# A change to a kernel

A Trainium2 kernel in raw Bass. Each change is traced through the code before it is run; then its result is given, and at the end why.

## The inputs

From the reference program:

~~~python
D_MODEL = 1024
BATCH = 1
SEQ = 256
DEPTH = 2
CHUNK = 64
N_A_LAYERS = DEPTH // 2
N_B_LAYERS = DEPTH - N_A_LAYERS
EPS = 1e-6
MA_HEADS = 8
MA_QK = 64
MA_V = D_MODEL // MA_HEADS
MA_CONV = 4
MA_QK_COLS = 2 * MA_HEADS * MA_QK
MA_PROJ = MA_QK_COLS + 2 * D_MODEL + 2 * MA_HEADS
SB_HEADS = 16
SB_DIM = D_MODEL // SB_HEADS
SB_BLOCK = 128
PEER_HEADS = 8
PEER_NKEYS = 128
PEER_EXPERTS = PEER_NKEYS * PEER_NKEYS
PEER_QDIM = 256
PEER_TOPK = 16
PEER_BLOCK = 128
PLE_DIM = 256
N_MIXERS = 2
D_FF = 2816
FFN_HALF = 0.5
MLA_HEADS = 16
MLA_Q_RANK = 512
MLA_KV_RANK = 256
MLA_NOPE = 64
MLA_ROPE = 32
MLA_V = 64
ROPE_THETA = 10000.0
FOX_HEADS = 16
FOX_HEAD_DIM = 64
Q_BLOCK = 128
N_MLA_LAYERS = (DEPTH + N_MIXERS - 1) // N_MIXERS
N_FOX_LAYERS = DEPTH // N_MIXERS
_drawn_inputs = setup_inputs
def setup_inputs(seed=0):
    out = dict(first_inputs(seed))
    for name, value in second_inputs(seed + 1).items():
        if name != "x":
            out[name + "_2"] = value
    return out
def setup_inputs(seed=0):
    import zlib
    import numpy as np
    out = dict(_drawn_inputs(seed))
    spreads = {}
    factors = {'ada_b': 3.315,
     'norm_mix_g': 6.409,
     'norm_ffn_g': 4.495,
     'ma_hnorm_g': 7.991,
     'kv_ada_b': 8.0,
     'kv_norm_g': 8.0,
     'k_norm_g': 8.0,
     'sb_q_norm_g': 8.0,
     'mla_g_q_lat_2': 3.612,
     'mla_g_qn_2': 3.76,
     'mla_g_kn_2': 3.477,
     'fox_g_qn_2': 3.949,
     'fox_g_kn_2': 3.056,
     'g_ple_2': 5.648}
    for name, (base, spread) in spreads.items():
        noise = np.random.default_rng([zlib.crc32(name.encode()), seed]).standard_normal(out[name].shape)
        drawn = base * np.exp(spread * noise) if base else spread * noise
        out[name] = __import__('jax').numpy.asarray(drawn.astype(out[name].dtype))
    for name, factor in factors.items():
        out[name] = (out[name] * factor).astype(out[name].dtype)
    return out
~~~

## The kernel

This version passes the check below. Parts that the changes do not touch are left out, as marked.

~~~python
import math
from contextlib import ExitStack
import numpy as np
import concourse.bass as bass
from concourse import mybir
F32 = mybir.dt.float32
F32R = mybir.dt.float32r
I32 = mybir.dt.int32
U32 = mybir.dt.uint32
ALU = mybir.AluOpType
ACT = mybir.ActivationFunctionType
AX = mybir.AxisListType
P = 128
# ... lines 14 to 17 left out
TW = 512
# ... lines 19 to 22 left out
SH, SD = 16, 64
# ... lines 24 to 31 left out
HG = 4
# ... lines 33 to 40 left out
def build(nc, d):
    ctx = ExitStack()
    with ctx:
        def sb(name, shape, dt=F32):
            return ctx.enter_context(nc.sbuf_tensor("sb_" + name, shape, dt))
        def sem(name):
            return ctx.enter_context(nc.semaphore(name))
        X = sb("x", [P, NT, D])
        H = sb("h", [P, NT, D])
# ... lines 50 to 52 left out
        XTF = nc.alloc_sbuf_tensor_at("sb_xT_whole", [P, 2 * KD * S], F32, offset=xt_at)
# ... lines 54 to 60 left out
        WHF = nc.alloc_sbuf_tensor_at("sb_w_hi_whole", [P, RING * UNIT], F32, offset=wh_at)
        GATE0 = WHF[:, 5 * UNIT:6 * UNIT]
        KVMOD = sb("kvmod", [P, 2 * D])
        warm = sb("warm", [P, TW], F32R)
        groups_sum = sb("groups_sum", [P, P])
        own_column = sb("own_column", [P, 32, 32])
        ident = sb("ident", [P, P])
        ones = sb("ones", [P, P])
        after = sb("after", [P, P])
# ... lines 70 to 75 stand in the diff
        ccol = sb("ccol", [P, KD])
        ss = sb("ss", [P, 64])
        rms = sb("rms", [P, 64])
        rs = sb("rs", [P, 64])
        unread = sb("unread", [P, 1])
        small = sb("small", [P, 256])
# ... lines 82 to 96 left out
        PS = ctx.enter_context(nc.psum_tensor("ps", [P, 8, TW], F32))
# ... lines 98 to 133 left out
        def linear(name, kc, tiles, width, out, fetch=None, root=None, soft=False, x=XT, of=None):
# ... lines 135 to 241 left out
        names = ["bank_ready", "bank_free0", "bank_free1", "rms_ready", "h_ready", "sq_ready", "sum_ready", "scaled_ready",
# ... lines 243 to 248 left out
                 "x_added", "chunk_turned", "chunk_hi", "chunk_lo", "root_ready", "rs_ready", "diag_ready", "rs_spread",
                 "row_ready", "gains_turned", "gates_scaled", "hidden_hi", "hidden_ready",
                 "cond_ready", "angles_ready", "sines_ready", "key_roots", "keys_ready", "roped", "decay_ready", "h_in_psum", "top_shifted", "top_exp", "picked",
                 "expert_free", "mix_free", "dots_ready", "gelu_ready", "weights_ready", "list_turned", "listed",
                 "weights_turned", "wide_ready",
# ... lines 254 to 260 stand in the diff
        def counts(st):
            k = st["kind"]
            c = {}
            n = len(st.get("ada", ()))
            if n:
                c = dict(parts_ready=n, whole_ready=n, whole_taken=n)
            c.update(own_counts(st))
            return c
        def own_counts(st):
# ... lines 270 to 272 left out
                c = dict(bank_ready=st["tiles"])
                if st["out"](0, 0)[0] == "residual":
                    c.update(x_added=2 * st["tiles"])
                else:
                    c.update(bank_free0=st["tiles"], bank_free1=st["tiles"])
# ... lines 278 to 286 left out
                c = dict(bank_ready=3 * st["tiles"], turned_taken0=n, turned_taken1=n)
# ... lines 288 to 313 left out
            elif k == "attend":
                n = AH // HG
# ... lines 316 to 374 left out
        def at(st, name, n=0):
# ... lines 376 to 475 left out
        w_kT = XTF[:, 0:2048].rearrange("p (a b) -> p a b", b=S)
# ... lines 477 to 481 left out
        w_qT = WHF[:, 3072:4096].rearrange("p (a b) -> p a b", b=P)
        w_log, w_lost = WHF[:, 0:1024], WHF[:, 1024:2048]
        w_att = [WHF[:, 2048:3072], WHF[:, 4096:5120]]
# ... lines 485 to 494 left out
        def by_block(x, t):
            return x[:, 0:(t + 1) * TW].rearrange("p (h b s) -> p b h s", b=t + 1, s=P)
# ... lines 497 to 513 left out
        def soft_small(g):
            return [small[:, 24 * g + n:24 * g + n + 2 * HG] for n in (0, 8, 16)]
# ... lines 516 to 534 left out
        r_table = [x[:, 0:NT * 2 * ROPE].rearrange("p (c t n) -> p c t n", c=2, t=NT) for x in (groups_sum, after)]
# ... lines 536 to 565 left out
        def lower_part(eng, e, st, q, turn=0):
# ... lines 567 to 569 left out
            e.tensor_tensor(lo, w, hi.bitcast(F32), ALU.subtract).then_inc(lo_ready, 1)
        block = ctx.enter_context(nc.Block())
        @block.sync
        def _(sp):
# ... lines 574 to 598 left out
            def load_gains(st):
# ... lines 600 to 605 left out
                for name in ("k_norm_g", "sb_q_norm_g"):
                    for c in range(2):
                        sp.dma_start(w_gains[row:row + 1, c * SD:(c + 1) * SD], d[name].unsqueeze(0)
# ... lines 609 to 614 left out
                for row, name in enumerate(("fox_g_qn", "fox_g_kn", "mla_g_qn", "mla_g_kn")):
                    sp.dma_start(w_head_gains[row:row + 1, :], d[name][0:64].unsqueeze(0)).then_inc(gains_loaded, 16)
# ... lines 617 to 660 left out
            sp.wait_ge(stored, 16)
        @block.gpsimd
        def _(pool):
            pool.memset(ident[:, :], 0.0)
            pool.memset(ones[:, :], 1.0)
# ... lines 666 to 672 stand in the diff
            pool.memset(eps_of[:, 0:1], MLA_D * EPS)
            pool.memset(eps_of[:, 1:2], FOX_D * EPS)
            pool.memset(m_v[:, :, :, MV:MV + 1], 1.0)
            pool.iota(iota16[:, :], pattern=[[1, 16]], base=0, channel_multiplier=0,
                      allow_small_or_imprecise_dtypes=True)
            pool.drain()
            for g in range(4):
                pool.memset(groups_sum[32 * g:32 * g + 1, :], 1.0)
                pool.drain()
            pool.affine_select(out=ident[:, :], in_=ident[:, :], compare_op=ALU.not_equal, fill=1.0,
# ... lines 683 to 689 stand in the diff
            pool.affine_select(out=upto[:, :], in_=ones[:, :], compare_op=ALU.is_ge, fill=0.0,
                               base=0, pattern=[[1, P]], channel_multiplier=-1)
            pool.affine_select(out=causal[:, :], in_=causal[:, :], compare_op=ALU.is_ge, fill=-MASKED,
                               base=P, pattern=[[-1, S]], channel_multiplier=1)
            pool.drain().then_inc(consts_ready, 1)
            def own_columns():
                pool.memset(own_column[:, :, :], 0.0)
                pool.drain()
                pool.affine_select(out=own_column[:, :, :], in_=own_column[:, :, :], compare_op=ALU.not_equal, fill=1.0,
# ... lines 699 to 727 left out
            def keys_scaled(st, k, source):
                pool.wait_ge(SEM["key_roots"], at(st, "key_roots", 1))
                for t in range(NT):
                    root = rs[:, t * AH:(t + 1) * AH].unsqueeze(2)
                    for lo, hi, x in source(t):
                        ins = pool.tensor_tensor(k(t)[:, :, lo:hi], x, root.to_broadcast([P, AH, hi - lo]), ALU.mult)
                ins.then_inc(SEM["keys_ready"], 1)
            def mla_in(st):
                keys_scaled(st, lambda t: a_k[:, t, :, :], lambda t: (
                    (0, NOPE, a_kn[:, t, :].rearrange("p (h e) -> p h e", e=NOPE)),
                    (NOPE, MLA_D, r_pe[:, t, :].unsqueeze(1).to_broadcast([P, AH, ROPE]))))
# ... lines 739 to 741 left out
            def queries(st):
                def lower_query(n):
                    pool.wait_ge(SEM["turned_taken0"], at(st, "turned_taken0", n + 1))
                    pool.tensor_tensor(QUERY[1][:, :, n, :], QUERY_RAW[:, :, n, :], QUERY[0][:, :, n, :].bitcast(F32), ALU.subtract
# ... lines 746 to 775 left out
        @block.tensor
        def _(pe):
            mm, tr = nc.tensor.matmul, nc.tensor.transpose
# ... lines 779 to 781 left out
            def keep_warm(products, bank=7):
                for _ in range(products):
                    mm(PS[:, bank, :], warm[:, 0:P], warm[:, :], start=True, stop=True)
# ... lines 785 to 788 left out
            def moving(st, q, turn, lhs, kc, width, halves, free):
                per = kc // 2
                for u in range(per):
# ... lines 792 to 795 left out
                    for t in range(halves):
                        if u == 0 and free is not None:
                            pe.wait_ge(SEM[f"bank_free{t}"], at(st, f"bank_free{t}", q - PAIRS + 1) + free)
                        for k in range(2):
                            for n, (a, b) in enumerate(PASSES):
                                ins = mm(PS[:, st["pairs"][q % PAIRS][t], 0:width], lhs(a, 2 * u + k, t), w[b][:, k, :],
# ... lines 802 to 810 left out
            def spread_roots(st, bank):
                if st["row_of"]:
                    pe.wait_ge(SEM["diag_ready"], at(st["row_of"], "diag_ready", 1))
                    for t in range(NT):
                        ins = mm(PS[:, bank, t * P:(t + 1) * P], ones[:, :], f_diag[:, t, :], start=True, stop=True)
# ... lines 816 to 841 left out
                for j in range(st["tiles"]):
# ... lines 843 to 865 left out
            def product(st, n, u, bank):
# ... lines 867 to 875 left out
                for k in range(2):
                    kk = 2 * u + k
                    g = kk % 4
                    ins = mm(PS[32 * g:32 * g + 32, bank, :], ccol[:, kk:kk + 1].to_broadcast([P, 32]), w[:, k, :],
                             start=kk < 4, stop=kk >= 4)
                ins.then_inc(used_, 1)
            def whole(st, n):
# ... lines 883 to 887 left out
                if c in COLUMNS:
                    for b in range(4):
                        ins = mm(PS[:, spare_pair(st, n)[1], b:b + 1], PARTIAL[0:k, n % 2, b * P:(b + 1) * P],
# ... lines 891 to 893 left out
                mm(PS[:, spare_pair(st, n)[1], :], groups_sum[0:k, c:c + 1].to_broadcast([k, P]), PARTIAL[0:k, n % 2, :],
# ... lines 895 to 908 left out
                for j in range(st["tiles"]):
# ... lines 910 to 1053 left out
            def fox_in(st):
# ... lines 1055 to 1060 left out
                for k in range(KD):
                    for n, (a, c) in enumerate(PASSES):
                        ins = mm(PS[:, 0, 0:S], w[c][:, k, :], XT[a][:, k, :], start=k + n == 0, stop=k == KD - 1 and n == 2)
# ... lines 1064 to 1093 left out
            def mlstm(st):
                q_of = lambda h: m_conv[(h % 2) * MQK:(h % 2 + 1) * MQK, h // 2, :]
                k_of = lambda h: m_conv[(h % 2) * MQK:(h % 2 + 1) * MQK, MH // 2 + h // 2, :]
                def scores(h):
# ... lines 1098 to 1100 left out
                    mm(PS[:, b, 0:S], ident[0:MH, h:h + 1].to_broadcast([MH, P]), g_m[0:MH, :],
                       start=True, stop=True).then_inc(SEM["decay_spread"], 1)
                    mm(PS[:, 2 + b, 0:S], k_of(h)[:, 0:P], q_of(h), start=True, stop=True)
                    mm(PS[:, 2 + b, S:S + P], k_of(h)[:, P:S], q_of(h)[:, P:S], start=True, stop=True
                       ).then_inc(SEM["scores_ready"], 1)
                scores(0)
                for h in range(MH):
# ... lines 1108 to 1116 left out
                    mm(PS[:, 4 + b, 0:MV + 1], m_p[:, b, 0:P], m_v[:, 0, h, :], start=True, stop=True)
                    mm(PS[:, 4 + b, 256:256 + MV + 1], m_p[:, b, P:S], m_v[:, 0, h, :], start=True, stop=False)
                    mm(PS[:, 4 + b, 256:256 + MV + 1], m_p[:, b, S:S + P], m_v[:, 1, h, :], start=False, stop=True
                       ).then_inc(SEM["pv_ready"], 1)
                whole(st, MH - 1)
            def queries(st):
# ... lines 1123 to 1129 left out
                def key_products(t, b0, bank):
                    for b in range(b0, b0 + 8):
# ... lines 1132 to 1135 left out
                        for n, (a, c) in enumerate(PASSES):
                            ins = mm(PS[:, bank + (b - b0) // 4, (b % 4) * P:(b % 4 + 1) * P],
# ... lines 1138 to 1153 left out
                for q in range(16):
                    j, u = divmod(q, 4)
                    w = [x.rearrange("p (k n) -> p k n", n=TW) for x in unit_of(st, q)]
                    for b in range(4):
# ... lines 1158 to 1160 left out
                        for k in range(2):
                            for m, (a, c) in enumerate(PASSES):
                                ins = mm(PS[:, QUERY_BANK[n], 0:S], w[c][:, k, b * P:(b + 1) * P], XT[a][:, 2 * u + k, :],
# ... lines 1164 to 1187 left out
            def weave(st):
                def gather(w, k):
# ... lines 1190 to 1204 left out
                    for c in range(2):
                        for g in range(TICK):
                            ins = mm(PS[32 * g:32 * g + 32, c, :], WIDE[:, k, g, :],
# ... lines 1208 to 1211 left out
                def chain(t):
# ... lines 1213 to 1223 left out
                    def column(x=w_xT):
# ... lines 1225 to 1228 left out
                        for u in range(4):
                            pe.wait_ge(w_loaded[units % RING], (units // RING + 1) * 16)
                            for k in range(2):
                                ins = mm(PS[:, 5 + cols % 3, :], x[:, 2 * u + k, :],
# ... lines 1233 to 1236 left out
                    def scores(g):
                        pe.wait_ge(SEM["tile_taken"], turns)
                        if g:
                            pe.wait_ge(SEM["lost_ready"], 4 * t + g)
                        for odd in range(2):
                            mm(PS[:, 3 + odd, 0:(t + 1) * 2 * P].rearrange("p (a b s) -> p a b s", a=2, s=P)[:, :, t, :],
                               upto[:, :], never[:, :].unsqueeze(1).to_broadcast([P, 2, P]), start=True, stop=False,
                               skip_group_check=True)
                        for b in range(t, -1, -1):
                            for pair in range(HG // 2):
                                for odd in range(2):
                                    rows, at_ = slice(odd * SD, odd * SD + SD), (pair * (t + 1) + b) * P
                                    ins = mm(PS[:, 3 + odd, at_:at_ + P],
                                             w_kT[rows, g * HG // 2 + pair, b * P:(b + 1) * P],
                                             w_qT[rows, g * HG // 2 + pair, :], start=b < t, stop=True,
# ... lines 1252 to 1265 stand in the diff
                            pe.wait_ge(SEM["values_taken"], 4 * t + g)
                        for h in range(HG):
                            hh = g * HG + h
                            for b in range(t + 1):
                                ins = mm(PS[:, 7, h * SD:(h + 1) * SD], by_block(w_att[g % 2], t)[:, b, h % 2 * 2 + h // 2, :],
                                         w_v[:, b, hh * SD:(hh + 1) * SD], start=b == 0, stop=b == t)
                        ins.then_inc(SEM["values_ready"], 1)
# ... lines 1273 to 1302 left out
                    pe.wait_ge(SEM["values_taken"], 4 * t + 4)
# ... lines 1304 to 1327 left out
                    for b in range(16):
                        ins = mm(PS[:, 3 + b // 4, b % 4 * P:(b % 4 + 1) * P], w_queryT[:, b, :],
# ... lines 1330 to 1336 left out
            def scores(st, g):
# ... lines 1338 to 1340 left out
                for h in range(HG):
                    hh = g * HG + h
                    for t, (bank, at_, n) in enumerate(((0, h * P, P), (1 + h // 2, (h % 2) * S, S))):
                        ins = mm(PS[:, b0 + bank, at_:at_ + n], st["qT"][0:dk, hh, t * P:(t + 1) * P],
                                 st["kT"][0:dk, hh, 0:n], start=True, stop=True)
                ins.then_inc(SEM["scores_ready"], 1)
            def attend(st):
# ... lines 1348 to 1359 left out
                def values(g):
# ... lines 1361 to 1367 left out
                    for h in range(HG):
                        hh = g * HG + h
                        o = lambda t: PS[:, g % 2, t * 256 + h * AV:t * 256 + (h + 1) * AV]
                        mm(o(0), probT[:, h * P:(h + 1) * P], v(0, hh), start=True, stop=True)
                        late = 4 * P + h * S
                        mm(o(1), probT[:, late:late + P], v(0, hh), start=True, stop=False)
                        ins = mm(o(1), probT[:, late + P:late + S], v(1, hh), start=False, stop=True)
# ... lines 1375 to 1386 left out
                for g in range(st["begun"], AH // HG):
# ... lines 1388 to 1401 left out
            def ffn(st):
                def gate_up(q, f, turn, lap):
                    for a in range(2):
                        w = [x.rearrange("p (k n) -> p k n", n=P) for x in unit_of(st, q + a, turn)]
                        bank = 2 * (f % 2) + a
                        for k in range(KD):
                            if a == 0 and isinstance(q, int) and q == 0:
                                chunks_ready(st, k + 1)
                            mm(PS[:, bank, :].rearrange("p (x s) -> p x s", x=2), w[0][:, k, :], XTB[:, k, :, :],
                               start=k == 0, stop=k == KD - 1, skip_group_check=True)
                            ins = mm(PS[:, bank, 0:S], w[1][:, k, :], XT[0][:, k, :], start=False, stop=k == KD - 1,
                                     skip_group_check=True)
                        ins.then_inc(unit_used, 1)
                def down(q, f, turn, lap):
                    pe.wait_ge(SEM["hidden_ready"], at(st, "hidden_ready", f + 1) + lap)
                    w = unit_of(st, q, turn)
                    for t in range(NT):
                        for n, (x, c) in enumerate(PASSES):
                            for half in range(2):
                                ins = mm(PS[:, 4 + 2 * t + half, :], f_hidden[x][:, f % 2, t * P:(t + 1) * P],
                                         w[c][:, half * TW:(half + 1) * TW], start=False, stop=False,
                                         skip_group_check=True)
# ... lines 1424 to 1426 left out
                for b in range(4):
                    mm(PS[:, 4 + b, :], zrow[:, 0:P], zrow[:, :], start=True, stop=False, skip_group_check=True)
# ... lines 1429 to 1437 left out
                for half in range(2):
                    for t in range(NT):
                        for n, (x, c) in enumerate(PASSES):
                            ins = mm(PS[:, 4 + 2 * t + half, :], f_hidden[x][:, (FB - 1) % 2, t * P:(t + 1) * P],
                                     w[c][:, half * TW:(half + 1) * TW], start=False, stop=n == 2, skip_group_check=True)
# ... lines 1443 to 1451 left out
        @block.scalar
        def _(act):
# ... lines 1454 to 1511 left out
                for j in range(st["tiles"]):
                    for q in range((j + 1) * per, min((j + 2) * per, st["units"])):
                        split_hi(act, st, q)
                    if j == st["tiles"] - 1:
# ... lines 1516 to 1544 left out
                for j in range(st["tiles"]):
                    for q in range(4 * j + 4, min(4 * j + 8, st["units"])):
                        split_hi(act, st, q)
                    if j == st["tiles"] - 1:
# ... lines 1549 to 1645 left out
            def mlstm(st):
                act.wait_ge(SEM["rowsT_ready"], at(st, "rowsT_ready"))
                f(m_floor, PS[:, 5, 0:NT * MH].rearrange("p (a b) -> p a b", b=MH), ACT.Exp
                  ).then_inc(SEM["floor_ready"], 1)
                for h in range(MH):
                    act.wait_ge(SEM["exponent_ready"], at(st, "exponent_ready", h + 1))
                    f(m_w[:, h % 2, :], m_w[:, h % 2, :], ACT.Exp).then_inc(SEM["exp_ready"], 1)
# ... lines 1653 to 1670 left out
            def queries(st):
# ... lines 1672 to 1682 left out
                def top_exp(half):
                    act.wait_ge(SEM["top_shifted"], at(st, "top_shifted", half + 1))
                    best = PICK_FIRST[half]["best"]
                    f(best, best, ACT.Exp).then_inc(SEM["top_exp"], 1)
# ... lines 1687 to 1750 left out
            def weave(st):
                def pick_exp(b, n):
                    act.wait_ge(SEM["top_shifted"], at(st, "top_shifted", n + 1))
                    f(b["best"], b["best"], ACT.Exp).then_inc(SEM["top_exp"], 1)
# ... lines 1755 to 1768 left out
                def chain(t):
# ... lines 1770 to 1796 left out
                    def soft(g):
                        act.wait_ge(SEM["z_ready"], 4 * t + g + 1)
                        x = w_log[:, 0:(t + 1) * TW]
                        f(x.rearrange("p (a b) -> p a b", a=2), PS[:, 3:5, 0:(t + 1) * 2 * P], ACT.Abs)
                        act.drain()
                        f(x, x, ACT.Exp, scale=-1.0)
# ... lines 1803 to 1829 left out
                    f(rms[:, 0:2 * SH], ss[:, 0:2 * SH], ACT.Sqrt, scale=1.0 / SD, bias=eps[:, 0:1]
                      ).then_inc(SEM["head_roots"], 1)
                    yield "head sums"
                    yield "head scales"
                    taken(w_kT[:, :, t * P:(t + 1) * P], gain=gain_cols[:, KEY_GAIN:KEY_GAIN + 1])
                    yield "turn keys"
                    taken(w_qT, gain=gain_cols[:, QUERY_GAIN:QUERY_GAIN + 1])
                    yield "turn queries"
# ... lines 1838 to 1846 stand in the diff
                        act.wait_ge(SEM["values_ready"], 4 * t + g + 1)
                        f(H[:, t, g * 256:(g + 1) * 256], PS[:, 7, 0:256], ACT.Copy).then_inc(SEM["values_taken"], 1)
                        yield "values"
                    taken(w_xT)
                    yield "turn values"
                    for j in range(2):
# ... lines 1853 to 1900 left out
            def mla_in(st):
# ... lines 1902 to 1942 left out
                load_table(ACT.Exp)
                exps(STAGES[st["n"] + 1], 0)
            def fox_in(st):
# ... lines 1946 to 1980 left out
                load_table(ACT.Exp)
# ... lines 1982 to 1984 left out
            def exps(st, g):
# ... lines 1986 to 1988 left out
                for t in range(NT):
                    for h in range(HG):
                        a0, n = (h * P, P) if t == 0 else (4 * P + h * S, S)
                        k, r = t * HG + h, 32 + t * AH + g * HG + h
                        f(prob[:, a0:a0 + n], prob[:, a0:a0 + n], ACT.Exp, bias=nmax[:, k:k + 1], scale=rs[:, r:r + 1],
                          accum_out=sums[:, k:k + 1])
                    act.drain().then_inc(SEM["exp_ready"], 1)
            def attend(st):
# ... lines 1997 to 2008 left out
                for g in range(st["begun"], AH // HG):
# ... lines 2010 to 2012 left out
                for g in range(1, AH // HG):
# ... lines 2014 to 2046 left out
        @block.vector
        def _(dve):
            v = nc.vector
            tt, ts, stt, cp = v.tensor_tensor, v.tensor_scalar, v.scalar_tensor_tensor, v.tensor_copy
# ... lines 2051 to 2084 left out
            def prep(st):
                n = 0
                for p in st["parts"]:
                    for c in range(p["chunks"]):
                        dve.wait_ge(SEM["chunk_hi"], at(st, "chunk_hi", n + 1))
                        stt(XT[1][:, p["xt"] + c, :], PS[:, st["bank0"] + n % 4, n // 4 * S:(n // 4 + 1) * S],
                            gain_cols[:, p["gain"] + c:p["gain"] + c + 1], XT[0][:, p["xt"] + c, :].bitcast(F32),
                            ALU.mult, ALU.subtract).then_inc(SEM["chunk_lo"], 1)
# ... lines 2093 to 2107 left out
            def linear(st):
# ... lines 2109 to 2112 left out
                for j in range(st["tiles"]):
                    for q in range((j + 1) * per, min((j + 2) * per, st["units"])):
                        split_lo(dve, st, q)
                    if j == st["tiles"] - 1:
                        ahead(st)
                    for t in range(NT):
                        what, dst, *gate = st["out"](t, j)
                        if what == "residual" or (what == "copy" and t == 1):
# ... lines 2121 to 2133 left out
                            elif gate[0] is None:
                                tt(dst, dst, src, ALU.add).then_inc(SEM["x_added"], 1)
                            else:
# ... lines 2137 to 2140 left out
                                tt(dst, dst, tmp, ALU.add).then_inc(SEM["x_added"], 1)
# ... lines 2142 to 2146 left out
            def linearT(st):
# ... lines 2148 to 2151 left out
                for j in range(st["tiles"]):
                    for q in range(4 * j + 4, min(4 * j + 8, st["units"])):
                        split_lo(dve, st, q)
                    if j == st["tiles"] - 1:
                        ahead(st)
                    for b in range(4) if parts_ else (1, 3):
                        n = 4 * j + b
                        if parts_:
                            dve.wait_ge(SEM["turned_taken0"], at(st, "turned_taken0", n + 1))
                            tt(st["dst"][1][:, n, :], PS[:, n % 8, 0:S], st["dst"][0][:, n, :].bitcast(F32),
                               ALU.subtract).then_inc(SEM["turned_taken1"], 1)
# ... lines 2163 to 2207 left out
            def taken(st, jobs):
                n = 0
                for _, chunks, width, dst in jobs:
                    for t in range(NT):
                        for c0 in range(0, chunks, 4):
                            c1 = min(c0 + 4, chunks)
                            if isinstance(dst, tuple):
                                dve.wait_ge(SEM["turned_taken0"], at(st, "turned_taken0", n + 1))
                                hi, lo = (x[0:width, c0:c1, t * P:(t + 1) * P] for x in dst)
                                tt(lo, PS[0:width, n % 8, 0:(c1 - c0) * P].rearrange("p (a b) -> p a b", b=P),
                                   hi.bitcast(F32), ALU.subtract).then_inc(SEM["turned_taken1"], 1)
# ... lines 2219 to 2281 left out
            def mlstm(st):
                def exponent(h):
                    b = h % 2
                    dve.wait_ge(SEM["decay_spread"], at(st, "decay_spread", h + 1))
                    for s in range(2):
                        cols = slice(0, S) if s == 0 else slice(S, S + P)
                        src = PS[:, b, 0:S] if s == 0 else PS[:, b, P:S]
                        stt(m_w[:, b, cols], src, -1.0,
                            m_rT[:, s, h:h + 1].to_broadcast([P, S if s == 0 else P]), ALU.mult, ALU.add)
                    dve.drain()
                    ts(m_w[:, b, :], m_w[:, b, :], 0.0, None, ALU.min).then_inc(SEM["exponent_ready"], 1)
                def take(h):
# ... lines 2294 to 2297 left out
                    cp(den[:, 0, 0:2].unsqueeze(2), num[:, :, MV:MV + 1])
                    dve.drain()
                    stt(den[:, 1, 0:2], den[:, 0, 0:2], -1.0, den[:, 0, 0:2], ALU.mult, ALU.max)
                    dve.drain()
                    tt(den[:, 2, 0:2].unsqueeze(2), den[:, 1, 0:2].unsqueeze(2), m_floor[:, :, h:h + 1], ALU.max)
# ... lines 2303 to 2310 left out
                for h in range(MH):
# ... lines 2312 to 2316 left out
                    tt(diag, diag, upto[:, :].unsqueeze(1).to_broadcast([P, 2, P]), ALU.mult)
# ... lines 2318 to 2321 left out
                    stt(m_p[:, b, :], PS[:, 2 + b, 0:3 * P], MQK ** -0.5, m_w[:, b, :], ALU.mult, ALU.mult
# ... lines 2323 to 2326 left out
            def best16(rows, vals, idx):
                for r, x, i in zip(rows, vals, idx):
                    v.max(x[:, 0:8], r)
                dve.drain()
                for r, x, i in zip(rows, vals, idx):
                    v.max_index(i[:, 0:8], x[:, 0:8], r)
                dve.drain()
                for r, x, i in zip(rows, vals, idx):
                    v.match_replace(out=r, in_to_replace=x[:, 0:8], in_values=r, imm_value=-HUGE)
                dve.drain()
                for r, x, i in zip(rows, vals, idx):
                    v.max(x[:, 8:16], r)
                dve.drain()
                for r, x, i in zip(rows, vals, idx):
# ... lines 2341 to 2346 left out
            def best_pairs(b):
# ... lines 2348 to 2350 left out
                tt(b["cand"].rearrange("p h (a b) -> p h a b", b=PTOP), b["top"][:, :, 0, :].unsqueeze(3).to_broadcast(full),
                   b["top"][:, :, 1, :].unsqueeze(2).to_broadcast(full), ALU.add)
# ... lines 2353 to 2355 left out
            def chosen(st, b, early=False):
                heads, t = b["heads"], b["t"]
                full = [P, heads, PTOP, PTOP]
                sums = b["sums"].unsqueeze(2).to_broadcast([P, heads, PTOP])
# ... lines 2360 to 2363 left out
                tt(b["best"], b["best"], sums, ALU.subtract).then_inc(SEM["top_shifted"], 1)
# ... lines 2365 to 2368 left out
                for place, half, out in ((b["rowf"], 0, b["exp_row"]), (b["colf"], 1, b["exp_col"])):
                    tt(hot, place.rearrange("p (h k) -> p h k", k=PTOP).unsqueeze(3).to_broadcast(full),
                       iota16[:, :].unsqueeze(1).unsqueeze(1).to_broadcast(full), ALU.is_equal)
                    dve.drain()
                    tt(hot, hot, b["top_atf"][:, :, half, :].unsqueeze(2).to_broadcast(full), ALU.mult)
                    dve.drain()
                    v.tensor_reduce(out=out.rearrange("p (h k) -> p h k", k=PTOP), in_=hot, axis=AX.X, op=ALU.add)
                    dve.drain()
                mine = slice(b["h0"] * PTOP, (b["h0"] + heads) * PTOP)
                if early:
                    dve.wait_ge(early_used, early_before)
                stt(EXPERTF[:, t, mine], b["exp_row"], float(PK), b["exp_col"], ALU.mult, ALU.add)
                dve.drain()
                cp(EXPERT[:, t, mine], EXPERTF[:, t, mine])
            def gates(st, b, n):
                heads, t = b["heads"], b["t"]
                sums = b["sums"].unsqueeze(2).to_broadcast([P, heads, PTOP])
                mine = slice(b["h0"] * PTOP, (b["h0"] + heads) * PTOP)
                dve.wait_ge(SEM["top_exp"], at(st, "top_exp", n + 1))
                v.tensor_reduce(out=b["sums"], in_=b["best"], axis=AX.X, op=ALU.add)
# ... lines 2389 to 2392 left out
            def queries(st):
                def lower_query(n):
                    dve.wait_ge(SEM["turned_taken0"], at(st, "turned_taken0", n + 1))
                    tt(QUERY[1][:, :, n, :], query_in(n), QUERY[0][:, :, n, :].bitcast(F32), ALU.subtract
# ... lines 2397 to 2401 left out
                tt(KEYS[1], KEYS_RAW, KEYS[0].bitcast(F32), ALU.subtract).then_inc(SEM["sub_lo"], 1)
# ... lines 2403 to 2423 left out
            def weave(st):
# ... lines 2425 to 2430 left out
                def gather(w, k):
                    layer, t, kind = window(w)
                    if kind == 0:
                        if k == 0:
                            dve.wait_ge(SEM["h_in_psum"], w // 2 + 1)
                        for n in range(TICK * k, TICK * k + TICK):
# ... lines 2437 to 2439 left out
                            v.tensor_tensor_reduce(out=x, in0=x, in1=PS[:, 0:2, :].rearrange("p a b -> p (a b)"), scale=1.0, scalar=0.0, op0=ALU.mult,
                                                   op1=ALU.add, accum_out=DOTS[:, t, n:n + 1]
# ... lines 2442 to 2446 left out
                    elif k == 0:
# ... lines 2448 to 2457 left out
                        for j in range(0, 32, 8):
                            tt(WIDE[:, j:j + 8, :, :], turned[:, j:j + 8, :].unsqueeze(3).to_broadcast([P, 8, 4, 32]),
                               own_column[:, j:j + 8, :].unsqueeze(2).to_broadcast([P, 8, 4, 32]), ALU.mult
# ... lines 2461 to 2463 left out
                def last_mix_in():
                    dve.wait_ge(SEM["mix_free"], 4 * PSLOTS)
                    for c in range(2):
                        cols = slice(c * TW, (c + 1) * TW)
                        tt(H[:, 1, cols], PS[:, c, :], mod(5)[:, cols], ALU.mult)
                        dve.drain()
                        tt(X[:, 1, cols], X[:, 1, cols], H[:, 1, cols], ALU.add).then_inc(SEM["x_ready"], 1)
                def mix_in(t, layer):
# ... lines 2472 to 2475 left out
                    tt(X[:, t, :], X[:, t, :], H[:, t, :], ALU.add).then_inc(SEM["x_ready"], 1)
                def chain(t):
                    x, h, nb = X[:, t, :], H[:, t, :], t + 1
                    view = lambda b: b[:, 0:nb * TW].rearrange("p (a b) -> p a b", a=2)
# ... lines 2480 to 2483 left out
                    def norm(shift, scale):
# ... lines 2485 to 2488 left out
                            tt(g, g, scale, ALU.mult)
                        row_factor(2)
                        stt(h, x, rs[:, ROOT:ROOT + 1], g, ALU.mult, ALU.mult)
                        dve.drain()
                        tt(h, h, shift, ALU.add).then_inc(SEM["normed"], 1)
# ... lines 2494 to 2504 stand in the diff
                    ts(h, x, rs[:, ROOT:ROOT + 1], None, ALU.mult).then_inc(SEM["normed"], 1)
                    yield "norm for keys"
                    yield "turn for keys"
                    for j in range(4):
                        yield "keys and values"
# ... lines 2510 to 2512 left out
                    for n, y in enumerate((w_k2, w_q2)):
                        dve.wait_ge(SEM["head_squares"], 2 * t + n + 1)
                        ins = v.tensor_reduce(out=ss[:, n * SH:(n + 1) * SH], in_=y.rearrange("p (h e) -> p h e", e=SD),
                                              axis=AX.X, op=ALU.add)
# ... lines 2517 to 2521 left out
                    ts(rs[:, SH:2 * SH], rs[:, SH:2 * SH], SD ** -0.5, None, ALU.mult)
                    dve.drain()
                    both = [y.rearrange("p (h e) -> p h e", e=SD) for y in (w_k, w_q)]
                    for n, y in enumerate(both):
                        tt(y, y, rs[:, n * SH:(n + 1) * SH].unsqueeze(2).to_broadcast([P, SH, SD]), ALU.mult
                           ).then_inc(SEM["heads_ready"], 1)
                    yield "head scales"
                    yield "turn keys"
                    yield "turn queries"
# ... lines 2531 to 2540 stand in the diff
                        yield "values"
                    yield "turn values"
                    for j in range(2):
                        dve.wait_ge(unit_used, used(st["unit0"] + len(st["loads"]) // NT * t + 24 + 4 * j + 3))
                        cols = slice(j * TW, (j + 1) * TW)
                        tt(h[:, cols], mod(2)[:, cols], PS[:, 5 + (12 * t + 6 + j) % 3, :], ALU.mult
                           ).then_inc(SEM["col_taken"], 1)
                        dve.drain()
                        ins = tt(x[:, cols], x[:, cols], h[:, cols], ALU.add)
# ... lines 2550 to 2578 left out
            def sums(st, n, src, dst, width):
                dve.wait_ge(SEM["sq_ready"], at(st, "sq_ready", n))
                return v.tensor_reduce(out=dst, in_=src.rearrange("p (h e) -> p h e", e=width), axis=AX.X, op=ALU.add)
# ... lines 2582 to 2585 left out
            def rope_tables():
                dve.wait_ge(SEM["sines_ready"], 1)
                cs = r_cs.rearrange("p (c t n) -> p c t n", c=2, t=NT)
                for n, table in enumerate(r_table):
                    g = r_gain[:, n * ROPE:(n + 1) * ROPE].rearrange("p (a b) -> p a b", a=2)
                    for c in range(2):
                        for t in range(NT):
                            tt(table[:, c, t, :].rearrange("p (a b) -> p a b", a=2),
                               cs[:, c, t, :].unsqueeze(1).to_broadcast([P, 2, ROPE // 2]), g, ALU.mult)
                dve.drain()
            def roped_key(st):
# ... lines 2597 to 2603 left out
                tt(r_pe[:, :, 0:half], r_pe_tmp[:, 0, :, 0:half], r_pe_tmp[:, 1, :, half:ROPE], ALU.subtract)
                tt(r_pe[:, :, half:ROPE], r_pe_tmp[:, 1, :, 0:half], r_pe_tmp[:, 0, :, half:ROPE], ALU.add)
            def query_heads(st, n):
# ... lines 2607 to 2610 left out
                for t in range(NT):
                    x = a_q[:, t, h0 * MLA_D:h1 * MLA_D].rearrange("p (h e) -> p h e", e=MLA_D)[:, :, NOPE:MLA_D]
                    for c in range(2):
                        tt(r_tmp[:, t, c, 0:h1 - h0, :], x,
                           r_table[0][:, c, t, :].unsqueeze(1).to_broadcast([P, h1 - h0, ROPE]), ALU.mult)
                dve.drain()
                for t in range(NT):
                    x = a_q[:, t, h0 * MLA_D:h1 * MLA_D].rearrange("p (h e) -> p h e", e=MLA_D)
                    y = r_tmp[:, t, :, 0:h1 - h0, :]
                    tt(x[:, :, NOPE:NOPE + half], y[:, 0, :, 0:half], y[:, 1, :, half:ROPE], ALU.subtract)
                    tt(x[:, :, NOPE + half:MLA_D], y[:, 1, :, 0:half], y[:, 0, :, half:ROPE], ALU.add)
# ... lines 2622 to 2695 left out
            def shifted(st, g):
# ... lines 2697 to 2701 left out
                tt(early, PS[:, b0, :].rearrange("p (h n) -> p h n", n=P),
                   causal[:, P:S].unsqueeze(1).to_broadcast([P, HG, P]), ALU.add)
                tt(late, PS[:, b0 + 1:b0 + 3, :].rearrange("p a (h n) -> p (a h) n", n=S),
                   causal[:, :].unsqueeze(1).to_broadcast([P, HG, S]), ALU.add)
                dve.drain().then_inc(SEM["scores_taken"], 1)
                v.tensor_reduce(out=nmax[:, 0:HG], in_=early, axis=AX.X, op=ALU.max, negate=True)
                v.tensor_reduce(out=nmax[:, HG:2 * HG], in_=late, axis=AX.X, op=ALU.max, negate=True)
                dve.drain()
                x = nmax.rearrange("p (t h) -> p t h", t=NT)
                tt(x, x, rs[:, 32:64].rearrange("p (t h) -> p t h", t=NT)[:, :, g * HG:(g + 1) * HG], ALU.mult
                   ).then_inc(SEM["max_ready"], 1)
            def attend(st):
                def out(g):
                    sums_, _, rsum = soft_small(g)
                    dve.wait_ge(SEM["exp_ready"], at(st, "exp_ready", 2 * g + 2))
                    v.reciprocal(rsum, sums_)
                    dve.drain()
                    dve.wait_ge(SEM["pv_ready"], at(st, "pv_ready", g + 1))
                    for t in range(NT):
                        tt(H[:, t, g * 256:(g + 1) * 256].rearrange("p (h n) -> p h n", n=AV),
                           PS[:, g % 2, t * 256:(t + 1) * 256].rearrange("p (h n) -> p h n", n=AV),
                           rsum[:, t * HG:(t + 1) * HG].unsqueeze(2).to_broadcast([P, HG, AV]), ALU.mult)
                    dve.drain().then_inc(SEM["pv_taken"], 1)
# ... lines 2725 to 2731 left out
                def heads_out(g):
                    dve.wait_ge(SEM["chunk_hi"], at(st, "chunk_hi", g + 1))
                    hi, lo = (x[:, 2 * g:2 * g + 2, :] for x in XT)
                    tt(lo, PS[:, 2, :].rearrange("p (a b) -> p a b", b=S), hi.bitcast(F32), ALU.subtract
                       ).then_inc(SEM["chunk_lo"], 1)
                for g in range(st["begun"], AH // HG):
# ... lines 2738 to 2750 left out
            def ffn(st):
                def hidden(fb, i):
# ... lines 2753 to 2755 left out
                    if fb == FB - 1:
                        for side in range(2):
                            dve.wait_ge(SEM["hidden_low"], at(st, "hidden_low", fb + 1 + side))
                            tt(f_both[:, b, side], PS[:, 2 * b + side, 0:S], f_low[:, b, side], ALU.add)
# ... lines 2760 to 2778 left out
                for c in range(2):
# ... lines 2780 to 2783 left out
                    for t in range(NT):
                        x = X[:, t, c * TW:(c + 1) * TW]
                        stt(x, PS[:, 4 + 2 * t + c, :], 0.5, x, ALU.mult, ALU.add).then_inc(SEM["x_added"], 1)
# ... lines 2787 to 2879 left out
~~~

## The check

Each version is built for the chip and then run in the instruction-level simulator with its race detector on. The run must end, and the outputs must be finite and agree with the reference within bounds. A version can fail by a data race, a semaphore race, a deadlock, NaN or inf, wrong values, a read of memory that it has not written, or a refusal by the build. The simulator fills memory that was never written with NaN and refuses most reads of bytes that still belong to an earlier tile.

## Change 1, to the kernel above

~~~diff
--- before.py
+++ after.py
@@ -70,6 +70,7 @@
         never = sb("never", [P, P])
         upto = sb("upto", [P, P])
         causal = sb("causal", [P, S])
+        minus = warm[:, 0:P].bitcast(F32)
         zrow = sb("zrow", [P, TW], F32R)
         iota16 = sb("iota16", [P, 16])
         eps = sb("eps", [P, 1])
@@ -254,7 +255,7 @@
                  "late_scored", "gains_taken", "gated", "parts_ready", "whole_ready", "whole_taken", "claimed",
                  "mix_taken", "x_ready", "norm_root", "normed", "tile_turned", "tile_taken", "col_ready", "col_taken",
                  "head_squares", "head_sums", "head_roots", "heads_ready", "z_ready", "soft_ready", "lost_ready",
-                 "between_ready", "exponent_in", "att_ready", "values_ready", "values_taken",
+                 "between_ready", "att_ready", "values_ready", "values_taken",
                  "key_scores", "score_ready", "queries_taken", "score_out0", "score_out1", "score_out2", "query_low", "sub_hi", "sub_lo", "scored", "side_turned", "side_hi", "side_lo"]
         SEM = {n: sem(n) for n in names}
         row_loaded = [sem(f"row_loaded{q}") for q in range(ROWS)]
@@ -666,7 +667,7 @@
             pool.memset(never[:, :], 0.0)
             pool.memset(causal[:, :], 0.0)
             pool.memset(zrow[:, :].bitcast(F32), 0.0)
-            pool.memset(warm[:, :].bitcast(F32), 1.0)
+            pool.memset(warm[:, :].bitcast(F32), -1.0)
             pool.memset(groups_sum[:, :], 0.0)
             pool.memset(eps[:, :], EPS)
             pool.memset(gain_cols[:, 70:74], 1.0)
@@ -683,7 +684,7 @@
                                base=0, pattern=[[-1, P]], channel_multiplier=1)
             pool.affine_select(out=groups_sum[:, 0:CHUNKS], in_=groups_sum[:, 0:CHUNKS], compare_op=ALU.not_equal, fill=1.0,
                                base=-SUMS, pattern=[[-1, CHUNKS]], channel_multiplier=1)
-            pool.affine_select(out=after[:, :], in_=ones[:, :], compare_op=ALU.is_gt, fill=0.0,
+            pool.affine_select(out=after[:, :], in_=minus, compare_op=ALU.is_ge, fill=0.0,
                                base=0, pattern=[[-1, P]], channel_multiplier=1)
             pool.affine_select(out=never[:, :], in_=never[:, :], compare_op=ALU.not_equal, fill=-MASKED,
                                base=0, pattern=[[-1, P]], channel_multiplier=1)
@@ -1252,14 +1253,25 @@
                                              skip_group_check=True)
                         pe.drain().then_inc(SEM["z_ready"], 1)
                     def between(g):
+                        for b in range(t, -1, -1):
+                            out = PS[:, 5 + b, :].rearrange("p (a b) -> p a b", b=P)
+                            if b == t:
+                                mm(out, upto[:, :], never[:, :].unsqueeze(1).to_broadcast([P, HG, P]), start=True,
+                                   stop=False, skip_group_check=True)
+                            for h in range(HG):
+                                pair, odd = h // 2, h % 2
+                                rows = slice(odd * SD, odd * SD + SD)
+                                mm(out[:, odd * 2 + pair, :], w_kT[rows, g * HG // 2 + pair, b * P:(b + 1) * P],
+                                   w_qT[rows, g * HG // 2 + pair, :], start=b < t, stop=False, skip_group_check=True)
                         pe.wait_ge(SEM["lost_ready"], 4 * t + g + 1)
-                        block = lambda b: by_block(w_lost, t)[:, b, :, :]
-                        out = lambda b: PS[:, 5 + b, :].rearrange("p (a b) -> p a b", b=P)
-                        ins = mm(out(t), after[:, :], block(t), start=True, stop=True)
-                        if t:
-                            mm(out(0), after[:, :], block(0), start=True, stop=False)
-                            ins = mm(out(0), ones[:, :], block(1), start=False, stop=True)
-                        ins.then_inc(SEM["between_ready"], 1)
+                        for b in range(t, -1, -1):
+                            out = PS[:, 5 + b, :].rearrange("p (a b) -> p a b", b=P)
+                            ins = mm(out, after[:, :], by_block(w_lost, t)[:, b, :, :], start=False, stop=b == t,
+                                     skip_group_check=True)
+                            if b < t:
+                                ins = mm(out, minus, by_block(w_lost, t)[:, t, :, :], start=False, stop=True,
+                                         skip_group_check=True)
+                        pe.drain().then_inc(SEM["between_ready"], 1)
                     def values(g):
                         pe.wait_ge(SEM["att_ready"], 4 * t + g + 1)
                         if g:
@@ -1838,9 +1850,9 @@
                     soft(0)
                     yield "first scores"
                     for g in range(4):
-                        act.wait_ge(SEM["exponent_in"], 4 * t + g + 1)
-                        x = w_att[g % 2][:, 0:(t + 1) * TW]
-                        f(x, x, ACT.Exp).then_inc(SEM["att_ready"], 1)
+                        act.wait_ge(SEM["between_ready"], 4 * t + g + 1)
+                        f(by_block(w_att[g % 2], t), PS[:, 5:6 + t, :].rearrange("p b (h s) -> p b h s", s=P), ACT.Exp
+                          ).then_inc(SEM["att_ready"], 1)
                         if g < 3:
                             soft(g + 1)
                         yield "between"
@@ -2494,11 +2506,9 @@
                     def lost(g):
                         z = PS[:, 3:5, 0:nb * 2 * P]
                         dve.wait_ge(SEM["soft_ready"], 4 * t + g + 1)
-                        if g >= 2:
-                            dve.wait_ge(SEM["values_ready"], 4 * t + g - 1)
-                        stt(view(w_lost), z, 0.0, view(w_log), ALU.max, ALU.add)
-                        stt(view(w_att[g % 2]), z, 0.0, view(w_log), ALU.min, ALU.subtract)
-                        dve.drain().then_inc(SEM["lost_ready"], 1)
+                        if g:
+                            dve.wait_ge(SEM["between_ready"], 4 * t + g)
+                        stt(view(w_lost), z, 0.0, view(w_log), ALU.max, ALU.add).then_inc(SEM["lost_ready"], 1)
                     mix_in(t, 0)
                     yield "mix in"
                     row_factor(1)
@@ -2531,10 +2541,6 @@
                     lost(0)
                     yield "first scores"
                     for g in range(4):
-                        y = w_att[g % 2][:, 0:nb * TW]
-                        dve.wait_ge(SEM["between_ready"], 4 * t + g + 1)
-                        tt(by_block(y, t), by_block(y, t), PS[:, 5:6 + t, :].rearrange("p b (h s) -> p b h s", s=P),
-                           ALU.subtract).then_inc(SEM["exponent_in"], 1)
                         yield "between"
                         if g < 3:
                             lost(g + 1)
~~~

### Trace

1. Hunks in order.
 - Line 73: new view `minus = warm[:, 0:P].bitcast(F32)`, no new bytes.
 - Names: semaphore `exponent_in` is dropped.
 - Pool setup: `warm` is filled with -1.0 instead of 1.0.
 - Pool setup: `after` is built from `minus` with `is_ge` instead of from `ones` with `is_gt`.
 - PE `between(g)`: mask and key-query products now go into banks 5 and 6 before the wait on `lost_ready`, then `after` and `minus` products over `w_lost`, then a drain that increments `between_ready`.
 - ScalarE: Exp reads banks 5 to 5+t and writes `w_att[g % 2]`, waiting on `between_ready`.
 - DVE `lost(g)`: writes only `w_lost`, and waits on `between_ready` at 4t+g when g > 0.
 - DVE loop: the subtraction and its `exponent_in` increment go.

2. Algebra. Let z be the score. `w_lost` is max(z,0) plus the log term, L = softplus(z). The old `w_att` was min(z,0) minus the log term, which is z - L. The old exponent was z_m - L_m - sum over k > m of L_k, or z_m - sum over k >= m of L_k. The new `after[k, m]` keeps -1 where k - m >= 0 and 0 elsewhere, so `after.T @ L` is minus the sum over k >= m. For block 0 at t = 1, every key of block 1 is later, and `minus` supplies -1 for all of them. The intended formula is equivalent.

3. Constants. `pool.memset(warm[:, :].bitcast(F32), -1.0)` stands before `pool.drain()`, and the `affine_select` that reads `minus` stands after it, so `minus` is written before its first read. `consts_ready` follows. `keep_warm` reads `warm` only as a product of equal numbers into a scratch bank, so its sign is harmless in the printed line. `minus` and `w_lost` are both F32, as `ones` and `w_lost` were. Other readers of `after` or `warm`, if any, lie in omitted lines; `r_table` uses `after` only as storage.

4. Mask. `upto` is 1 for k <= m and `never` carries -MASKED on the diagonal, so the product is -MASKED where n <= m. In `between`, block t starts with this product over four slots of 128, 512 fp32, exactly one bank. The scores that follow have `start=False` and accumulate. A masked entry has L near 0 and a very negative exponent, so Exp gives 0. That matches the old result.

5. Head order. The new slot is `odd * 2 + pair`. `w_lost` is written through a view whose leading dim is the odd bank, with pairs inside it. `values` reads slot `h % 2 * 2 + h // 2`. All three agree. The Exp operands are both [128, t+1, 4, 128]. ScalarE may read PSUM and write SBUF.

6. Semaphores at t = 0, g = 0. DVE writes `w_lost` and sets `lost_ready` to 1. PE passes its wait for 1, finishes and sets `between_ready` to 1. ScalarE passes its wait for 1 and sets `att_ready` to 1. At g = 1, DVE waits `between_ready` >= 1 before overwriting `w_lost`, which covers PE's reads for g = 0. At t = 1, g = 3, the values are 8 for `lost_ready`, and DVE waits for 7 before it. No cycle shows, and no remaining printed line names `exponent_in`.

7. Does ScalarE's `soft(g + 1)` overwrite `w_log` while DVE's `lost(g)` reads it? ScalarE first waits `between_ready` at 4t+g+1. PE reaches that increment only after `lost_ready` at 4t+g+1, which is attached to the DVE instruction that read `w_log`. This closes. For `w_att`, ScalarE waits `values_ready` at 4t+g+1 in each trip, so the write at g + 2 comes after PE's reads at g.

8. Can PE write banks 5 and 6 early, now that its first products precede the `lost_ready` wait? For g > 0 the previous reader is ScalarE's Exp. `values(g - 1)` waits `att_ready` at 4t+g, after that Exp, so an order in which it precedes `between(g)` is safe. The loop placing these calls is in omitted lines 1273 to 1302 and stays undecided. For g = 0 the earlier column data of keys and queries passed through `heads_ready` and `tile_taken` before `scores(0)`.

9. Written bits in block t. At t = 0, bank 5 is opened once by the mask with `start=True`. Scores h = 0 to 3 use `start=False`, then `after` uses `start=False`. All 512 columns keep their bits and all terms add. This path is sound arithmetically. The same holds for bank 6 at t = 1, b = 1.

10. Written bits at t = 1, b = 0, bank 5. There is no mask product. The line is `mm(out[:, odd * 2 + pair, :], ..., start=b < t, stop=False, ...)`, so `start` is True for all four heads. Does each start affect only its own 128 columns? The Trainium skill's PSUM page says that a starting matmul clears the bits over the entire 2 KiB bank in every quadrant it writes, leaving data in place. Each output here covers 128 partitions, so all four quadrants.
 - h = 0, slot 0: columns 0-127 written, bits set there only.
 - h = 1, slot 2: bits of the whole bank cleared, then set on 256-383.
 - h = 2, slot 1: cleared, then set on 128-255.
 - h = 3, slot 3: cleared, then set on 384-511.
 Afterwards only slot 3 has its bits set.

11. The next write is `mm(out, after[:, :], by_block(w_lost, t)[:, 0, :, :], start=False, stop=b == t, ...)` over all 512 columns. Slot 3 accumulates onto z. Slots 0, 1 and 2 have clear bits and are overwritten, so z disappears. The `minus` product then adds correctly onto that. For three heads in four, the exponent for keys 0-127 and queries 128-255 is -sum L instead of z - sum L. `skip_group_check=True` turns off the group check and does not restore bits.

12. Did `scores` not use the same `start=b < t`? There each block-0 slot is written once and never accumulated, and its diagonal slots are finished before the first clearing start. Cleared bits do no harm there.

13. Size. The weight is exp(z) times too small or too large in slots 0 to 2. Queries just after 128 have few block-1 keys to decay through, so late block-0 keys keep real weight, and a positive z of a few units turns a weight near 1 into a small one. All exponents remain at most 0, since L >= 0, so the result is finite. The same bank is reopened this way in all four groups g.

14. Row tiles. h = 0 reads rows 0-63 and h = 1 reads rows 64-127, both into one bank, back to back. `scores` sends the two parities to banks 3 and 4. The Trainium skill's PSUM page warns that writes from different row tiles into one bank and quadrant can collide. Here this occurs from t = 0 on. Whether the race detector compares two writes on the TensorE queue is not shown, so this is a possible bank-conflict failure rather than a traced one.

15. Weighing. The written-bit loss in bank 5 at t = 1 is certain on every schedule, and finite. The row-tile conflict would come earlier if reported, but that rests on the detector. The handshakes and space show no failure. The forecast is wrong values in the second 128 positions, with a bank conflict as the alternative.

Verdict before the run: it gives wrong values (chance of passing: 4 in 100).

### Result

The version failed with a data race.

~~~text
PsumBankConflict: PSUM bank conflict (core 0): PE WRITE(ps) and the earlier PE WRITE(ps) both use PSUM bank 5, partitions 0-31, and nothing orders them: the earlier instruction is PE instruction #1725 and engine PE is only synchronized with PE instructions through #1723. PSUM collision: two Tensor Engine matmuls from different row tiles (stationary operands at SBUF partitions 0 and 64, tiling mode 64x128) write the same PSUM bank quadrant (partitions 0-127 and 0-127) without ordering. The PE array runs different row tiles of one tiling mode concurrently; on trn2 this is NRT error 1004 (PSUM_COLLISION) at 4 or more fp32 columns per matmul and silently wrong sums at 1-2 columns.
Prior Instruction I-8430 :  PE Matmult out=[dt.float32@ps_set+2560:[[4096, 128], [1, 128]]] in=[dt.float32@sb_w_hi_whole_51_set+3072:[[6144, 64], [1, 128]], dt.float32@sb_xT_whole_49_set:[[4096, 64], [1, 128]]] start_tensor_calc=False stop_tensor_calc=False tile_size=(64, 128) tile_position=(0, 0) 
Current Instruction I-8431 :  PE Matmult out=[dt.float32@ps_set+2816:[[4096, 128], [1, 128]]] in=[dt.float32@sb_w_hi_whole_51_set+396288:[[6144, 64], [1, 128]], dt.float32@sb_xT_whole_49_set+262144:[[4096, 64], [1, 128]]] start_tensor_calc=False stop_tensor_calc=False tile_size=(64, 128) tile_position=(64, 0) 
~~~

## Trying a fix

Step 14 found this: I-8430 (h = 0, offset 2560, slot 0) and I-8431 (h = 1, offset 2816, slot 2) both write bank 5. Repair: one bank per parity, as in `scores`; Exp follows. Step 10's clearing starts become `start=False`, leaving only the mask opening each bank.

~~~diff
--- before.py
+++ after.py
@@ -1254,22 +1254,22 @@
                         pe.drain().then_inc(SEM["z_ready"], 1)
                     def between(g):
+                        wide = (t + 1) * 2 * P
+                        out = [PS[:, 5 + odd, 0:wide].rearrange("p (a b s) -> p a b s", a=2, s=P) for odd in range(2)]
+                        for odd in range(2):
+                            mm(out[odd][:, :, t, :], upto[:, :], never[:, :].unsqueeze(1).to_broadcast([P, 2, P]),
+                               start=True, stop=False, skip_group_check=True)
                         for b in range(t, -1, -1):
-                            out = PS[:, 5 + b, :].rearrange("p (a b) -> p a b", b=P)
-                            if b == t:
-                                mm(out, upto[:, :], never[:, :].unsqueeze(1).to_broadcast([P, HG, P]), start=True,
-                                   stop=False, skip_group_check=True)
                             for h in range(HG):
                                 pair, odd = h // 2, h % 2
                                 rows = slice(odd * SD, odd * SD + SD)
-                                mm(out[:, odd * 2 + pair, :], w_kT[rows, g * HG // 2 + pair, b * P:(b + 1) * P],
-                                   w_qT[rows, g * HG // 2 + pair, :], start=b < t, stop=False, skip_group_check=True)
+                                mm(out[odd][:, pair, b, :], w_kT[rows, g * HG // 2 + pair, b * P:(b + 1) * P],
+                                   w_qT[rows, g * HG // 2 + pair, :], start=False, stop=False, skip_group_check=True)
                         pe.wait_ge(SEM["lost_ready"], 4 * t + g + 1)
-                        for b in range(t, -1, -1):
-                            out = PS[:, 5 + b, :].rearrange("p (a b) -> p a b", b=P)
-                            ins = mm(out, after[:, :], by_block(w_lost, t)[:, b, :, :], start=False, stop=b == t,
-                                     skip_group_check=True)
-                            if b < t:
-                                ins = mm(out, minus, by_block(w_lost, t)[:, t, :, :], start=False, stop=True,
-                                         skip_group_check=True)
+                        for odd in range(2):
+                            if t:
+                                mm(out[odd][:, :, 0, :], minus, by_block(w_lost, t)[:, t, 2 * odd:2 * odd + 2, :],
+                                   start=False, stop=False, skip_group_check=True)
+                            mm(PS[:, 5 + odd, 0:wide], after[:, :], w_lost[:, odd * wide:(odd + 1) * wide],
+                               start=False, stop=True, skip_group_check=True)
                         pe.drain().then_inc(SEM["between_ready"], 1)
                     def values(g):
@@ -1852,6 +1852,6 @@
                     for g in range(4):
                         act.wait_ge(SEM["between_ready"], 4 * t + g + 1)
-                        f(by_block(w_att[g % 2], t), PS[:, 5:6 + t, :].rearrange("p b (h s) -> p b h s", s=P), ACT.Exp
-                          ).then_inc(SEM["att_ready"], 1)
+                        f(w_att[g % 2][:, 0:(t + 1) * TW].rearrange("p (a b) -> p a b", a=2),
+                          PS[:, 5:7, 0:(t + 1) * 2 * P], ACT.Exp).then_inc(SEM["att_ready"], 1)
                         if g < 3:
                             soft(g + 1)
~~~

Each bank now receives one 64-row tile position plus full-row products. Its only clearing start precedes every score; at t = 1 the block-0 scores overwrite on clear bits and set them, so later products add. Each bank uses at most 512 columns. New risk: bank 6 is now written at t = 0, though the tile chain before `scores(0)` likely covers its former reader. The left-out call order of `between` and `values` also matters. A pass is likely. Chance of passing: 83 in 100.

The patched version passed the check.

The pass confirms that the check accepts one bank per head parity (not run on a chip). The patch cures the fault: the 64-row products of one bank now come from one row tile. The clearing starts were mended in the same run, so no run shows what either mend does alone. It gives up the single bank at t = 0. The forecast's remarks on bank 6's former reader and on the call order of `between` and `values` rest on left-out lines; the pass shows only that the check found no hazard there. A PE drain wherever the parity changes would be another way to order the writes, but it was not tried.

## Why change 1 failed

The deciding rule is in the message and on the Trainium skill's PSUM page: different row tiles of one tiling mode may not write one bank and quadrant without ordering, even at disjoint columns. Before the change `between` held only full-row products, and `scores` kept the parities apart through `PS[:, 3 + odd, ...]`. The message gives error 1004 from four fp32 columns up; these products write 128, so the fault is one that a chip can report too, though no chip run is shown.

The trace in hindsight. Step 14 reached the real pair but called it "a possible bank-conflict failure", and step 15 ranked it below the lost bits. Step 14 left open whether the detector compares two writes on the TensorE queue. The cited page measures a collision for such writes, and the check lists "a data race", the heading under which this `PsumBankConflict` was reported. `rows` and `5 + b` show the conflict at the first t = 0 group, before any t = 1 product.

Step 9 is right about the written bits, but "This path is sound arithmetically" does not clear the path: its h = 0 and h = 1 writes are the colliding pair.

Steps 10 and 11 name a second fault. The PSUM page's clearing rule supports it, but the failing version stopped earlier, so its effect was not run. The patched version does not have it: the mask alone opens each bank, and at t = 1 the block-0 scores, with `start=False`, overwrite where the bits are clear and set them, so the `w_lost` products add.

To carry over. When matmuls from different row tiles of one tiling mode (here stationary operands that start at SBUF partitions 0 and 64) are moved to new PSUM outputs, check that no two of these tiles write one bank and quadrant unless something beyond queue order puts one write after the other. Disjoint columns and issue order on TensorE do not protect them.
